# A change to a kernel

A Trainium2 kernel in Tile. Each change is traced through the code before it is run; then its result is given, and at the end why.

## The inputs

From the reference program:

~~~python
D_MODEL = 1024
BATCH = 1
SEQ = 1024
DEPTH = 4
N_MIXERS = 4
EPS = 1e-6
CONV_WIDTH = 1024
CONV_K = 3
FOX_HEADS = 8
FOX_HEAD_DIM = 128
FOX_WIDTH = FOX_HEADS * FOX_HEAD_DIM
Q_BLOCK = 128
GDN_HEADS = 8
GDN_HEAD_DIM = 128
GDN_WIDTH = GDN_HEADS * GDN_HEAD_DIM
GDN_CONV_K = 4
GDN_CHUNK = 64
SWA_HEADS = 16
SWA_KV_HEADS = 4
SWA_GROUP = SWA_HEADS // SWA_KV_HEADS
SWA_HEAD_DIM = 64
SWA_WIDTH = SWA_HEADS * SWA_HEAD_DIM
SWA_KV_WIDTH = SWA_KV_HEADS * SWA_HEAD_DIM
WINDOW = 128
ROPE_THETA = 10000.0
N_CONV_LAYERS = (DEPTH + 3) // 4
N_FOX_LAYERS = (DEPTH + 2) // 4
N_GDN_LAYERS = (DEPTH + 1) // 4
N_SWA_LAYERS = DEPTH // 4
kernel_name = "hybrid_interleaved_mixers"
_drawn_inputs = setup_inputs
def setup_inputs(seed: int = 0) -> dict:
    key = jax.random.key(seed)
    ks = jax.random.split(key, 24)
    f32 = jnp.float32
    D = D_MODEL
    def lin(k, shape):
        return jax.random.normal(k, shape, f32) * (shape[-2] ** -0.5)
    x = jax.random.normal(ks[0], (BATCH, SEQ, D), f32)
    offset = jax.random.randint(ks[1], (BATCH, 1), 0, 1024, dtype=jnp.int32)
    positions = offset + jnp.arange(SEQ, dtype=jnp.int32)[None, :]
    norm_w = 1.0 + 0.1 * jax.random.normal(ks[2], (DEPTH, D), f32)
    final_norm_w = 1.0 + 0.1 * jax.random.normal(ks[3], (D,), f32)
    conv_w_in = lin(ks[4], (N_CONV_LAYERS, D, 4 * CONV_WIDTH))
    conv_w_conv = jax.random.normal(ks[5], (N_CONV_LAYERS, CONV_K, CONV_WIDTH), f32) * (CONV_K ** -0.5)
    conv_w_out = lin(ks[6], (N_CONV_LAYERS, CONV_WIDTH, D))
    fox_w_in = lin(ks[7], (N_FOX_LAYERS, D, 4 * FOX_WIDTH + FOX_HEADS))
    fox_b_f = jax.random.uniform(ks[8], (N_FOX_LAYERS, FOX_HEADS), f32, 1.0, 5.0)
    fox_w_out = lin(ks[9], (N_FOX_LAYERS, FOX_WIDTH, D))
    gdn_w_in = lin(ks[10], (N_GDN_LAYERS, D, 4 * GDN_WIDTH + 2 * GDN_HEADS))
    gdn_w_conv = jax.random.normal(ks[11], (N_GDN_LAYERS, GDN_CONV_K, 3 * GDN_WIDTH), f32) * (GDN_CONV_K ** -0.5)
    gdn_a_log = jnp.log(jax.random.uniform(ks[12], (N_GDN_LAYERS, GDN_HEADS), f32, 1.0, 16.0))
    dt = jnp.exp(jax.random.uniform(ks[13], (N_GDN_LAYERS, GDN_HEADS), f32, math.log(1e-3), math.log(1e-1)))
    gdn_dt_bias = dt + jnp.log(-jnp.expm1(-dt))
    gdn_norm_w = 1.0 + 0.1 * jax.random.normal(ks[14], (N_GDN_LAYERS, GDN_HEAD_DIM), f32)
    gdn_w_out = lin(ks[15], (N_GDN_LAYERS, GDN_WIDTH, D))
    swa_w_in = lin(ks[16], (N_SWA_LAYERS, D, 2 * SWA_WIDTH + 2 * SWA_KV_WIDTH))
    swa_sinks = 0.5 * jax.random.normal(ks[17], (N_SWA_LAYERS, SWA_HEADS), f32)
    swa_w_out = lin(ks[18], (N_SWA_LAYERS, SWA_WIDTH, D))
    return {"x": x, "positions": positions, "norm_w": norm_w, "final_norm_w": final_norm_w,
            "conv_w_in": conv_w_in, "conv_w_conv": conv_w_conv, "conv_w_out": conv_w_out,
            "fox_w_in": fox_w_in, "fox_b_f": fox_b_f, "fox_w_out": fox_w_out,
            "gdn_w_in": gdn_w_in, "gdn_w_conv": gdn_w_conv, "gdn_a_log": gdn_a_log, "gdn_dt_bias": gdn_dt_bias,
            "gdn_norm_w": gdn_norm_w, "gdn_w_out": gdn_w_out,
            "swa_w_in": swa_w_in, "swa_sinks": swa_sinks, "swa_w_out": swa_w_out}
def setup_inputs(seed=0):
    import zlib
    import numpy as np
    out = dict(_drawn_inputs(seed))
    spreads = {}
    factors = {'swa_sinks': 22.402}
    for name, (base, spread) in spreads.items():
        noise = np.random.default_rng([zlib.crc32(name.encode()), seed]).standard_normal(out[name].shape)
        drawn = base * np.exp(spread * noise) if base else spread * noise
        out[name] = __import__('jax').numpy.asarray(drawn.astype(out[name].dtype))
    for name, factor in factors.items():
        out[name] = (out[name] * factor).astype(out[name].dtype)
    return out
~~~

## The kernel

This version passes the check below. Parts that the changes do not touch are left out, as marked.

~~~python
import itertools
import math
from contextlib import ExitStack
import numpy as np
import concourse.bass as bass
import concourse.tile as tile
from concourse import bass_utils, mybir
from concourse.masks import make_identity
from concourse._compat import with_exitstack
F32 = mybir.dt.float32
F32R = mybir.dt.float32r
I32 = mybir.dt.int32
# ... lines 13 to 17 left out
P = 128
D = 1024
S = 1024
NC_ = D // P
NH = 2
HT = S // NH
EPS = 1e-6
WB = 6
NB = 3
# ... lines 27 to 33 left out
class Core:
    def __init__(self, ctx, tc, a):
# ... lines 36 to 40 left out
        self.wp = ec(tc.tile_pool(name="wp", bufs=1))
        self.wk = ec(tc.tile_pool(name="wk", bufs=1))
        self.small = ec(tc.tile_pool(name="small", bufs=2))
# ... lines 44 to 55 left out
        nc.gpsimd.affine_select(out=self.cmask, in_=self.cmask, pattern=[[-1, P]], compare_op=ALU.is_ge,
                                fill=1e30, base=0, channel_multiplier=1)
        self.mhalf = self.const.tile([P, 8], F32, name="mhalf")
        nc.vector.memset(self.mhalf, -0.5)
    def params(self):
# ... lines 61 to 70 left out
        taps = self.tmp("hf", 2)[:96, :P]
# ... lines 72 to 87 left out
    def psum(self, tag, bufs=None):
        n = {"pj": 3, "tr": 2}.get(tag, 1) if bufs is None else bufs
        return self.ps.tile([P, 512], F32, name="ps_" + tag, tag=tag, bufs=n)
    def load_w(self, src, cols=P, eng=None):
        return [self.load_wk(src[j * 512:(j + 1) * 512, :], cols, eng) for j in range(2)]
    def load_wk(self, src, cols, eng=None):
        return self.split_w(self.raw_wk(src, cols), cols, eng)
    def raw_wk(self, src, cols):
        raw = self.wp.tile([P, 4, P], F32, name="wraw", bufs=3)
        self.nc.sync.dma_start(out=raw[:, :, :cols], in_=src.rearrange("(c p) n -> p c n", p=P))
        return raw
    def split_w(self, raw, cols, eng=None):
        nc = self.nc
        hi = self.wp.tile([P, 4, P], F32R, name="whi", bufs=WB)
        lo = self.wp.tile([P, 4, P], F32R, name="wlo", bufs=WB)
        nc.scalar.copy(hi[:, :, :cols], raw[:, :, :cols])
        (eng or nc.gpsimd).tensor_tensor(lo[:, :, :cols], raw[:, :, :cols], hi[:, :, :cols].bitcast(F32), op=ALU.subtract)
        return hi, lo
    def proj(self, w, half, m=P):
        return finish(self.proj_steps(w, half, m))
    def proj_steps(self, w, half, m=P, ps=None, cs=range(NC_)):
        nc = self.nc
        ps = self.psum("pj") if ps is None else ps
        for c in cs:
            hi, lo = w[c // 4]
            hi, lo = hi[:, c % 4, :m], lo[:, c % 4, :m]
# ... lines 114 to 116 left out
            nc.tensor.matmul(ps[:m, :], lo, xhi, start=False, stop=(c == NC_ - 1))
            yield 64
        return ps
    def tmp(self, name, bufs=1):
        return self.wk.tile([P, HT], F32, name=name, tag=name, bufs=bufs)
    def gate2(self, w, c, half):
        finish(self.gate2_steps(w, c, half))
    def gate2_steps(self, w, c, half):
        nc = self.nc
        ps = yield from self.proj_steps(w, half)
        y = self.Y[c][half]
        nc.scalar.activation(y, ps, AF.Tanh, scale=0.5)
        nc.vector.scalar_tensor_tensor(y, y, 1.0, ps, op0=ALU.add, op1=ALU.mult)
    def split_y(self, c, half):
        nc = self.nc
        y = self.Y[c][half]
        nc.scalar.copy(self.hhi[c][half], y)
        nc.vector.tensor_tensor(self.hlo[c][half], y, self.hhi[c][half].bitcast(F32), op=ALU.subtract)
# ... lines 135 to 141 left out
    def rms_rows(self, rs):
        nc = self.nc
        dg = self.tmp("acc").rearrange("p (b k) -> p b k", k=P)
# ... lines 145 to 150 left out
    def norm_half(self, layer, half, rs):
        nc = self.nc
        rb = self.rms_rows(rs)
        for c in range(NC_):
            hf = self.tmp("hf", 2)
            nc.vector.scalar_tensor_tensor(
                hf, self.Y[c][half], self.col("norm_w", layer * NC_ + c), rb, op0=ALU.mult, op1=ALU.mult)
            nc.scalar.copy(self.hhi[c][half], hf)
            eng = nc.gpsimd if c % 2 else nc.vector
            eng.tensor_tensor(self.hlo[c][half], hf, self.hhi[c][half].bitcast(F32), op=ALU.subtract)
    def start(self, layer, wsrc, st):
        nc = self.nc
        x = self.a["x"]
        E = mybir.EngineType
        scratch = itertools.cycle(("t", "cs", "sz"))
        xb, raws = [], []
        for b in range(8):
            xb.append(st.tile([P, D], F32, name="xb", bufs=8))
            n = 2 if b == 3 else 1
            for q in range(n):
                qs = slice(q * D // n, (q + 1) * D // n)
# ... lines 172 to 174 left out
            for i in {3: (0, 1, 2), 7: (3,)}.get(b, ()) if wsrc else ():
                raws.append(self.raw_wk(wsrc[i // 2][i % 2 * 512:(i % 2 + 1) * 512, :], P))
# ... lines 177 to 189 left out
        def arrive(half, c):
# ... lines 191 to 196 left out
            nc.scalar.copy(self.Y[c][half], pts[half][c])
        with self.tc.manual_schedule(engines={E.PE, E.Activation, E.DVE}):
            for half in range(NH):
                ssqs.append(self.small.tile([P, 4, 2], F32, name="ssq"))
            for c, t in enumerate(("sc", "sc", "ov", "pj", "pj", "pj")):
                pts[0][c] = self.psum(t, {"sc": 2}.get(t))
            for b in range(4):
                for q in range(2):
                    stats(0, b, slice(q * 512, (q + 1) * 512), q)
# ... lines 206 to 213 left out
            self.pre = [[self.split_w(raw, P, nc.vector) for raw in raws[:2]]]
            for c in range(1, AHEAD):
                arrive(0, c)
            self.pre.append([self.split_w(raw, P) for raw in raws[2:3]])
            for half in range(NH):
                lows = []
                for c in range(NC_ + 1):
                    if c < NC_:
                        hf = st.tile([P, HT], F32, name=next(scratch), bufs=2)
                        nc.vector.scalar_tensor_tensor(
                            hf, self.Y[c][half], self.col("norm_w", layer * NC_ + c), rb, op0=ALU.mult, op1=ALU.mult)
                        nc.scalar.copy(self.hhi[c][half], hf)
                        arrive(half, c + (2 if half else AHEAD))
                        lows.append((c, hf))
                    if c:
                        e, hf = lows.pop(0)
                        nc.vector.tensor_tensor(self.hlo[e][half], hf, self.hhi[e][half].bitcast(F32), op=ALU.subtract)
                    if half == 0 and c in (1, 2, 3, 4):
                        stats(1, c - 1, slice(0, D), 0)
                    if half == 0 and c == 4:
                        self.pre[1] += [self.split_w(raw, P) for raw in raws[3:]]
# ... lines 235 to 244 left out
    def out_half(self, half, wload, nxt, last):
        nc = self.nc
        acc = self.tmp("acc")
# ... lines 248 to 250 left out
        for fo in range(0 if half else 3):
            w = wload(fo)
            early.append((w, (yield from self.proj_steps(w, half, cs=range(NC_ - 1)))))
        if early:
            yield 0
        for fo in range(NC_):
            xr = self.tmp("xr", 2)
            nc.sync.dma_start(out=xr, in_=self.xd[fo][half])
            if early:
                w, ps = early.pop(0)
                ps = yield from self.proj_steps(w, half, ps=ps, cs=(NC_ - 1,))
            else:
                ps = yield from self.proj_steps(wload(fo), half)
# ... lines 264 to 269 left out
            else:
                sq = self.tmp("hf", 2)
# ... lines 272 to 275 left out
            if last and fo == 4:
                for b in range(4):
                    ots[b] = self.fin.tile([P, D], F32, name="ot", bufs=8)
                    pt = self.out_rows(half, b, 0)
                    if b % 2:
                        nc.scalar.copy(ots[b][:, 0:512], pt)
# ... lines 282 to 310 left out
def layer_conv(k, out):
    nc = k.nc
    w_in = k.a["conv_w_in"][0]
    with k.tc.tile_pool(name="cv", bufs=2) as p:
        k.start(0, [w_in[:, j * 1024:j * 1024 + P] for j in (1, 2)], p)
        for f in range(NC_):
# ... lines 317 to 319 left out
            for n in names:
                c0 = off[n] * 1024 + f * P
                w[n] = k.pre.pop(0) if k.pre else k.load_w(w_in[:, c0:c0 + P])
# ... lines 323 to 325 left out
            def one_c(h):
                ps = k.proj(w["c"], h)
                cs = p.tile([P, HT], F32, name="cs", bufs=2)
                nc.scalar.copy(cs, ps)
# ... lines 330 to 353 left out
            if f == 0:
                t = []
                for h in range(2):
                    t.append(one_v(h, one_c(h)))
# ... lines 358 to 374 left out
def layer_fox(k, out):
    nc = k.nc
    w_in = k.a["fox_w_in"][0]
    sc = 1.0 / math.sqrt(128.0)
    wload = lambda j, hd: k.load_w(w_in[:, j * 1024 + hd * P:j * 1024 + (hd + 1) * P])
    with k.tc.tile_pool(name="fx", bufs=1) as p:
        def keys(w, h):
            ps = yield from k.proj_steps(w, h)
            hi = p.tile([P, HT], F32R, name="khi", bufs=3)
            lo = p.tile([P, HT], F32R, name="klo", bufs=3)
            nc.scalar.copy(hi, ps)
            nc.vector.tensor_tensor(lo, ps, hi.bitcast(F32), op=ALU.subtract)
            return hi, lo
        def queries(w, h):
            ps = yield from k.proj_steps(w, h)
            hi = p.tile([P, HT], F32R, name="qhi", bufs=2)
            lo = p.tile([P, HT], F32R, name="qlo", bufs=2)
            nc.scalar.mul(hi, ps, -sc)
            nc.vector.scalar_tensor_tensor(lo, ps, -sc, hi.bitcast(F32), op0=ALU.mult, op1=ALU.subtract)
            return hi, lo
        def wvalues(hd):
            w = []
            c0 = 2048 + hd * P
            for j in range(4):
                rows = w_in[j * 256:(j + 1) * 256, :].rearrange("(c p) n -> p c n", p=P)
                if hd:
                    raw = k.wp.tile([P, 2, 256], F32, name="wraw", bufs=3)
                    hi = k.wp.tile([P, 2, 256], F32R, name="whi", bufs=WB)
                    lo = k.wp.tile([P, 2, 256], F32R, name="wlo", bufs=WB)
                else:
                    flat = lambda nm, dt, bufs: p.tile([P, 528], dt, name=nm, bufs=bufs).rearrange("p (c n) -> p c n", n=264)
                    raw = p.tile([P, S], F32, name="c_b" if j % 2 else "c_m", bufs=1)[:, :528].rearrange("p (c n) -> p c n", n=264)
                    hi = flat("phi" if j % 2 else "plo", F32R, 2)
                    lo = flat("lg", F32R, 5)
                    nc.sync.dma_start(out=raw[:, :, 256:264], in_=rows[:, :, 4096:4104])
                nc.sync.dma_start(out=raw[:, :, 0:256], in_=rows[:, :, c0:c0 + 256])
                nc.scalar.copy(hi, raw)
                nc.gpsimd.tensor_tensor(lo, raw, hi.bitcast(F32), op=ALU.subtract)
                w.append((hi, lo))
            return w
        def values(w, b, fl):
            n = 256 if fl is None else 264
            ps = k.psum("pj")[:, :n]
            tok = slice((b % 4) * P, (b % 4 + 1) * P)
# ... lines 419 to 425 left out
            lo = p.tile([P, 256], F32R, name="vlo", bufs=10)
            nc.scalar.mul(hi, ps[:, 0:256], 0.5)
            nc.vector.scalar_tensor_tensor(lo, ps[:, 0:256], 0.5, hi.bitcast(F32), op0=ALU.mult, op1=ALU.subtract)
            if fl is not None:
                nc.vector.tensor_copy(fl[:, b, :], ps[:, 256:264])
            return hi, lo
        wk_, wq = wload(1, 0), wload(0, 0)
        ks0 = [(yield from keys(wk_, 0))]
        qs0 = [(yield from queries(wq, 0))]
# ... lines 435 to 441 left out
        nc.gpsimd.affine_select(out=tri, in_=tri, pattern=[[1, P]], compare_op=ALU.is_ge,
                                fill=0.0, base=0, channel_multiplier=-1)
        def gates():
# ... lines 445 to 448 left out
            nc.vector.scalar_tensor_tensor(fl, fl, 0.0, ab, op0=ALU.min, op1=ALU.subtract)
# ... lines 450 to 461 left out
        for hd in range(8):
            if hd == 0:
                ks, qs = ks0, qs0
                wv = wvalues(0)
                ks.append(finish(keys(wk_, 1)))
                qs.append(finish(queries(wq, 1)))
                vs = [values(wv, b, fl) for b in range(8)]
                gates()
            else:
                wk_, wq = wload(1, hd), wload(0, hd)
                ks = [finish(keys(wk_, h)) for h in range(NH)]
# ... lines 473 to 481 left out
            wz = wload(3, hd)
# ... lines 483 to 487 left out
            for j in range(4):
                pq = []
                for i in (2 * j, 2 * j + 1):
                    pq.append(fox_probs(k, p, i, qs, ks, c_b, c_m))
                ov = k.psum("ov")
                qw = 2 * P
                for kk in range(j + 1):
# ... lines 495 to 498 left out
                    for kb in (2 * kk, 2 * kk + 1):
# ... lines 500 to 506 left out
                        offs.append((kb, off, at - off))
                    hi = p.tile([P, 528], F32R, name="phi", bufs=2)
                    lo = p.tile([P, 528], F32R, name="plo", bufs=2)
                    nc.scalar.copy(hi[:, :at], pt[:, :at])
                    nc.vector.tensor_tensor(lo[:, :at], pt[:, :at], hi[:, :at].bitcast(F32), op=ALU.subtract)
                    for kb, off, w in offs:
                        vhi, vlo = vs[kb]
                        ksl = slice((hd % 2) * P, (hd % 2 + 1) * P)
                        o = ov[:, qw - w:qw]
                        nc.tensor.matmul(o, vhi[:, ksl], hi[:, off:off + w], start=(kb == 0), stop=False)
                        nc.tensor.matmul(o, vhi[:, ksl], lo[:, off:off + w], start=False, stop=False)
# ... lines 518 to 522 left out
def fox_probs(k, p, i, qs, ks, c_b, c_m):
    nc = k.nc
    qhi, qlo = qs[i // 4]
    qsl = slice((i % 4) * P, (i % 4 + 1) * P)
# ... lines 527 to 533 left out
    for k0 in range(0, n, HT):
# ... lines 535 to 552 left out
        out.append((lg, w))
    for t, (lg, w) in enumerate(out):
# ... lines 555 to 560 left out
    return [lg for lg, _ in out]
def rope_tables(k, p):
    nc = k.nc
    tabs = [[k.dram.tile([P, HT], F32, name=f"tab{j}_{h}") for h in range(NH)] for j in range(2)]
# ... lines 565 to 592 left out
def layer_swa(k, out):
    nc = k.nc
    w_in = k.a["swa_w_in"][0]
    with k.tc.tile_pool(name="sw", bufs=1) as p:
        tab = [[p.tile([P, HT], F32, name=f"rt{j}_{h}") for h in range(NH)] for j in range(2)]
# ... lines 598 to 605 left out
        nc.gpsimd.affine_select(out=band[:, :P], in_=band[:, :P], pattern=[[1, P]], compare_op=ALU.is_gt,
                                fill=1e30, base=0, channel_multiplier=-1)
        nc.gpsimd.affine_select(out=band[:, P:], in_=band[:, P:], pattern=[[-1, P]], compare_op=ALU.is_ge,
                                fill=1e30, base=0, channel_multiplier=1)
        def rope(w, h, scale):
            ps = yield from k.proj_steps(w, h)
            a = p.tile([P, HT], F32, name="ra", bufs=2)
            if scale == 1.0:
                nc.scalar.copy(a, ps)
# ... lines 615 to 624 left out
        def values(half):
            for b in range(4 * half, 4 * half + 4):
                ps = k.psum("pj")[:, :256]
                tok = slice((b % 4) * P, (b % 4 + 1) * P)
                for c in range(NC_):
                    xhi, xlo = k.hhi[c][half][:, tok], k.hlo[c][half][:, tok]
                    hi, lo = wv[c // 2][0][:, c % 2, :], wv[c // 2][1][:, c % 2, :]
                    nc.tensor.matmul(ps, xhi, hi, start=(c == 0), stop=False)
                    nc.tensor.matmul(ps, xhi, lo, start=False, stop=False)
# ... lines 634 to 636 left out
                nc.vector.scalar_tensor_tensor(vv[b][:, :, 64:128], pv4, 0.5, vv[b][:, :, 0:64].bitcast(F32),
                                               op0=ALU.mult, op1=ALU.subtract)
        def keys(w, h):
            ka[h] = yield from rope(w, h, 1.0)
        def split_keys(m, h):
            a = ka[h]
            kh = [p.tile([P, HT], F32R, name=f"kh{v}_{h}") for v in range(2)]
            kl = p.tile([P, HT], F32R, name=f"kl_{h}")
            for u in range(2):
                src = slice(u * 64, u * 64 + 64)
                for o in range(2):
                    eng = nc.scalar.copy if o else nc.vector.tensor_copy
                    eng(kh[u][o * 64:o * 64 + 64, :], a[src, :])
                nc.vector.tensor_tensor(kl[src, :], a[src, :], kh[u][src, :].bitcast(F32), op=ALU.subtract)
            kk[m, h] = kh, kl
        def queries(w, g, h):
            odd = g // 2 % 2
            a = yield from rope(w, h, -0.125)
            pair = []
            for u in range(2):
                q = p.tile([P, HT], F32R, name="qst", bufs=4)
                src = slice(u * 64, u * 64 + 64)
                hs = slice(odd * 64, odd * 64 + 64)
                ls = slice(64 - odd * 64, 128 - odd * 64)
                nc.scalar.copy(q[hs, :], a[src, :])
                if u == odd:
                    hsrc = q[hs, :]
# ... lines 664 to 667 left out
                nc.vector.tensor_tensor(q[ls, :], a[src, :], hsrc.bitcast(F32), op=ALU.subtract)
                pair.append(q)
            qs[g, h] = pair
        wload = lambda c0: k.load_w(w_in[:, c0:c0 + P])
        ka, kk, qs, wz = {}, {}, {}, {}
        def window(g):
            n = g + 1
            yield from k.gate2_steps(wz[g], g, 1)
            if n == 8:
                return
            yield from queries(wq[n], n, 0)
            if n < 7:
                wq[n + 1] = wload((n + 1) * P)
            yield from queries(wq[n], n, 1)
            if n % 4 == 0:
                wk_ = wload(1024 + n // 4 * P)
                for h in range(NH):
                    yield from keys(wk_, h)
            wz[n] = wload(1536 + n * P)
            yield from k.gate2_steps(wz[n], n, 0)
        wk_ = wload(1024)
        wq = {0: wload(0)}
        for h in range(NH):
            yield from keys(wk_, h)
            split_keys(0, h)
            yield from queries(wq[0], 0, h)
        wv = []
        for j in range(4):
            raw = k.wp.tile([P, 2, 256], F32, name="wraw", bufs=3)
            nc.sync.dma_start(out=raw, in_=w_in[j * 256:(j + 1) * 256, 1280:1536].rearrange("(c p) n -> p c n", p=P))
            hi = k.wp.tile([P, 2, 256], F32R, name="whi", bufs=WB)
            lo = k.wp.tile([P, 2, 256], F32R, name="wlo", bufs=WB)
            nc.scalar.copy(hi, raw)
            nc.gpsimd.tensor_tensor(lo, raw, hi.bitcast(F32), op=ALU.subtract)
            wv.append((hi, lo))
        for h in range(NH):
            values(h)
        wz[0] = wload(1536)
        finish(k.gate2_steps(wz[0], 0, 0))
        wq[1] = wload(P)
        with k.tc.manual_schedule(engines={mybir.EngineType.PE}):
            blks = {}
            def stage(n):
                if n in blks and next(blks[n], None) == "end":
                    del blks[n]
            def slot(fill, units):
                bud[0] += units
                while bud[0] > 0:
                    if fill is out and held[0]:
                        bud[0] = 0
                        return
                    c = next(fill, None)
# ... lines 720 to 724 left out
            for n in range(64 + 4):
                g, i = n // 8, n % 8
                if i == 0 and g < 8:
                    if n:
                        finish(fill)
                    fill, bud[0] = window(g), 0
# ... lines 731 to 735 left out
                for s in range(3):
                    stage(n - (0, 2, 3)[s])
# ... lines 738 to 740 left out
                    if s == 2:
                        stage(n - 4)
# ... lines 743 to 745 left out
                    if g < 7:
                        slot(fill, 2 * 64 if g == 3 else 4 * 64 // 3)
                    elif g == 7:
                        if n * 3 + s < 56 * 3 + 7:
                            k.split_y(n * 3 + s - 56 * 3, 0)
                        if slot(fill, 85):
                            fill = out
# ... lines 753 to 755 left out
def swa_block(k, p, g, i, q, kk, vv, sk, band):
    nc = k.nc
    kv = g // 2
    hs = slice((kv % 2) * 64, (kv % 2) * 64 + 64)
    qsl = slice((i % 4) * P, (i % 4 + 1) * P)
# ... lines 761 to 766 left out
    for kb in kbs:
        if runs and runs[-1][0] == kb // 4:
            runs[-1][2] += P
        else:
            runs.append([kb // 4, (kb % 4) * P, P])
    for u in range(2):
        at = 0
        for h, k0, w in runs:
            kh, kl = kk[g // 4, h]
            nc.tensor.matmul(ps[:, u, at:at + w], q[u][:, qsl], kh[kv % 2][:, k0:k0 + w], start=True, stop=False)
            nc.tensor.matmul(ps[:, u, at:at + w], q[u][hs, qsl], kl[hs, k0:k0 + w], start=False, stop=True)
            at += w
    for u in range(2):
        hd = 2 * g + u
# ... lines 781 to 795 left out
    hi = p.tile([P, HT], F32R, name="phi", bufs=2)
    lo = p.tile([P, HT], F32R, name="plo", bufs=2)
    nc.scalar.copy(hi[:, :2 * n], pt[:, :2 * n])
    nc.vector.tensor_tensor(lo[:, :2 * n], pt[:, :2 * n], hi[:, :2 * n].bitcast(F32), op=ALU.subtract)
    yield
    ov = k.psum("ov")
    for j, kb in enumerate(kbs):
        for x in (hi, lo):
            nc.tensor.matmul(ov[:, :256], vv[kb][:, kv, :], x[:, j * 256:(j + 1) * 256],
                             start=(j == 0 and x is hi), stop=(j == len(kbs) - 1 and x is lo))
    o = p.tile([P, P], F32, name="o", bufs=3)
    nc.scalar.copy(o[0:64, 0:P], ov[64:128, 0:P])
    nc.scalar.copy(o[64:128, 0:P], ov[0:64, P:2 * P])
# ... lines 809 to 814 left out
class Gdn:
    def __init__(self, k, p):
        self.k, self.p = k, p
        nc = self.nc = k.nc
        self.w_in = k.a["gdn_w_in"][0]
        dt = lambda nm: [[k.dram.tile([P, HT], F32, name=f"{nm}{hd}_{h}") for h in range(NH)] for hd in range(8)]
        self.kT_d, self.kd_d, self.E_d = dt("gkT"), dt("gkd"), dt("gE")
        self.LT_d = [[k.dram.tile([4 * 129, P], F32, name=f"gLT{hd}_{h}") for h in range(NH)] for hd in range(8)]
        self.T_d = [[k.dram.tile([P, 32 * 32], F32, name=f"gT{b}_{t}") for t in range(2)] for b in range(2)]
# ... lines 824 to 826 left out
    def gate_setup(self):
        k, p, nc = self.k, self.p, self.nc
        self.wg = k.load_w(self.w_in[:, 4096:4112], 16)
# ... lines 830 to 836 left out
        nc.gpsimd.affine_select(out=self.tri, in_=self.tri, pattern=[[1, P]], compare_op=ALU.is_ge,
                                fill=0.0, base=0, channel_multiplier=-1)
        self.g_d, self.eg_d = (k.dram.tile([8, S], F32, name=n) for n in ("g_d", "eg_d"))
        self.br_d = [[k.dram.tile([1, HT], F32, name=f"gbr{hd}_{h}") for h in range(NH)] for hd in range(8)]
        self.cols = p.tile([P, 4, 8, 8], F32, name="cols")
        self.kg = p.tile([P, 16, 4], F32, name="kg")
        self.egl = p.tile([P, 8, 8], F32, name="egl")
    def gates(self):
        k, p, nc = self.k, self.p, self.nc
        pc, cols = self.pc, self.cols
        lg = []
        for h in range(NH):
            ps = yield from k.proj_steps(self.wg, h, 16)
            lg.append(p.tile([P, HT], F32, name="cv", bufs=2)[0:16])
            nc.scalar.copy(lg[h], ps[0:16, :])
        yield None
        pt = k.psum("tr")
# ... lines 854 to 860 stand in the diff
        beta = cols[:, 0]
        nc.scalar.activation(beta, lt[:, 0:8, :], AF.Tanh, scale=0.5)
        nc.vector.tensor_scalar(beta, beta, 0.5, 0.5, op0=ALU.mult, op1=ALU.add)
        nc.vector.scalar_tensor_tensor(e, x, -1.0, x, op0=ALU.mult, op1=ALU.max)
        nc.scalar.activation(e, e, AF.Exp, scale=-1.0)
        nc.vector.tensor_scalar(wt, e, 1.0, None, op0=ALU.add)
        nc.scalar.activation(q, wt, AF.Ln)
        nc.vector.scalar_tensor_tensor(wt, wt, -1.0, e, op0=ALU.add, op1=ALU.subtract)
        nc.scalar.activation(e, q, AF.Exp, scale=-1.0)
        nc.vector.tensor_tensor(e, e, wt, op=ALU.mult)
        nc.vector.scalar_tensor_tensor(x, x, 0.0, q, op0=ALU.max, op1=ALU.add)
        nc.vector.tensor_tensor(x, x, e, op=ALU.subtract)
# ... lines 873 to 878 left out
        G = tmp[:, 5]
# ... lines 880 to 883 left out
        nc.vector.tensor_tensor(flat(cols[:, 3]), ps[:, 64:128], flat(G), op=ALU.subtract)
# ... lines 885 to 887 left out
        for i, src in enumerate((G, eg)):
            nc.tensor.transpose(ps[0:64, 128 + i * P:128 + (i + 1) * P], flat(src), k.ident)
        for i, dst in enumerate((self.g_d, self.eg_d)):
            row = p.tile([P, P], F32, name="sn", bufs=3)[0:64]
            nc.vector.tensor_copy(row, ps[0:64, 128 + i * P:128 + (i + 1) * P])
            nc.sync.dma_start(out=dst.rearrange("h (b t) -> (h b) t", t=P), in_=row)
        yield None
    def col(self, q, hd, h):
        return self.cols[:, q, hd, h * 4:(h + 1) * 4]
    def colb(self, q, hd, h):
# ... lines 898 to 904 stand in the diff
        cb = p.tile([P, HT + 3], F32, name="cb", bufs=2)
        nc.scalar.copy(cb[:, 3:], ps)
        if h == 0:
            nc.vector.memset(cb[:, 0:3], 0.0)
            self.halo[grp] = p.tile([P, 3], F32, name="halo", bufs=3)
            nc.gpsimd.tensor_copy(self.halo[grp], cb[:, HT:HT + 3])
        else:
            nc.gpsimd.tensor_copy(cb[:, 0:3], self.halo[grp])
        u = p.tile([P, HT], F32, name="cu", bufs=2)
# ... lines 914 to 919 stand in the diff
            self.final = nc.vector.scalar_tensor_tensor(o, o, 1.0, u, op0=ALU.add, op1=ALU.mult)
        else:
            nc.scalar.activation(o, u, AF.Silu)
        return o
    def to_tokens(self, t):
        pt = self.k.psum("tr")
        for c in range(4):
            self.nc.tensor.transpose(pt[:, c * P:(c + 1) * P], t[:, c * P:(c + 1) * P], self.k.ident)
        return pt.rearrange("p (c d) -> p c d", d=P)
    def sumsq(self, pt, name):
        nc, p = self.nc, self.p
        ss = p.tile([P, 4], F32, name=name, bufs=3)
        for c in range(4):
            jk = p.tile([P, P], F32, name="jk", bufs=1)
            nc.scalar.activation(jk, pt[:, c, :], AF.Square, accum_out=ss[:, c:c + 1])
        return ss
    def decay(self, hd, h):
        p, nc = self.p, self.nc
        b4 = lambda t: t.rearrange("p (c d) -> p c d", d=P)
# ... lines 939 to 960 stand in the diff
        nc.gpsimd.tensor_tensor(rk, rk, k.mhalf[:, 0:4], op=ALU.pow)
# ... lines 962 to 984 stand in the diff
            nc.tensor.matmul(pa[:, cs], kr[:, cs], kr[:, cs], start=True, stop=True)
# ... lines 986 to 993 stand in the diff
        if hd % 4 == 0 and h == 0:
            self.U = self.p.tile([P, 32, 32], F32, name="sU", bufs=2)
        at = (hd % 4) * 32 + h * 16
        src = self.LT_d[hd][h]
        diag = bass.AP(tensor=src.tensor, offset=src.offset, ap=[[32 * 129, 16], [P, 32], [1, 32]])
        self.nc.sync.dma_start(out=self.U[at:at + 16], in_=diag)
    def solve(self, b, U):
        p, nc = self.p, self.nc
        T = p.tile([P, 32, 32], F32, name="sT")
# ... lines 1003 to 1005 left out
        for i in range(1, 32):
            step = HT // i
            for n0 in range(0, i, step):
                n1 = min(i, n0 + step)
# ... lines 1010 to 1021 left out
    def advance(self, b, n):
        if b not in self.sol:
            self.sol[b] = self.solve(b, self.U)
        for _ in range(n):
            if next(self.sol[b], 0) == 0:
                break
    def loads(self, hd, h):
        k, p, nc = self.k, self.p, self.nc
        LT = p.tile([P, HT], F32, name="LT", bufs=3)
        nc.sync.dma_start(out=LT.rearrange("p (c i) -> p c i", i=P), in_=self.chunks(self.LT_d[hd][h]))
        TT = p.tile([P, 4, P], F32, name="TT", bufs=NB)
        nc.gpsimd.memset(TT, 0.0)
        T1 = p.tile([P, 4, 64], F32, name="T1", bufs=1)
        nc.gpsimd.memset(T1, 0.0)
        base = (hd % 4) * 32 + h * 16
        for q in range(4):
            qs = slice(32 * q, 32 * q + 32)
            src = [self.T_d[hd // 4][t][base:base + 16, :].rearrange("(c q) (r n) -> q r c n", q=4, n=32)[q] for t in range(2)]
            nc.sync.dma_start(out=TT[qs, :, qs], in_=src[1])
            if q < 3:
                nc.sync.dma_start(out=T1[qs, :, 32:64] if q == 1 else T1[qs, :, 0:32], in_=src[0])
        kT = p.tile([P, HT], F32, name="kT", bufs=NB)
        nc.sync.dma_start(out=kT, in_=self.kT_d[hd][h])
        return LT, TT, T1, kT
    def merge(self, LT, TT, T1):
        k, p, nc = self.k, self.p, self.nc
        LT = LT.rearrange("p (c i) -> p c i", i=P)
        ps = k.psum("pj")
        v32 = lambda a, rows: ps[rows, a:a + 128].rearrange("p (c n) -> p c n", n=32)
        fst = [slice(64 * q, 64 * q + 32) for q in range(2)]
        snd = [slice(64 * q + 32, 64 * q + 64) for q in range(2)]
# ... lines 1053 to 1064 left out
        nc.scalar.copy(T1[snd[0], :, 0:32], v32(128, snd[0]))
        for q in range(2):
            nc.scalar.copy(TT[fst[q], :, snd[q]], v32(128, fst[q]))
        yield 40
        lo, up = slice(0, 64), slice(64, 128)
        v64 = lambda rows: ps[rows, 256:512].rearrange("p (c n) -> p c n", n=64)
        for c in range(4):
            nc.tensor.matmul(v64(up)[:, c, :], LT[lo, c, up], T1[lo, c, :], start=True, stop=True)
# ... lines 1073 to 1075 left out
        for c in range(4):
            nc.tensor.matmul(v64(lo)[:, c, :], Q6[up, c, :], TT[up, c, up], start=True, stop=True)
        nc.scalar.copy(TT[lo, :, up], v64(lo))
        yield 44
    def wload(self, j, hd):
        if hd < 8:
            self.w[j] = self.k.load_w(self.w_in[:, j * 1024 + hd * P:j * 1024 + (hd + 1) * P])
    def prepare(self, hd, h):
        k, p, nc = self.k, self.p, self.nc
        hs = slice(h * HT, (h + 1) * HT)
        LT, TT, T1, kT = self.ahead.pop(0)
        E = p.tile([P, HT], F32, name="LT", bufs=3)
        nc.sync.dma_start(out=E, in_=self.E_d[hd][h])
        eg = p.tile([P, HT], F32, name="LT", bufs=3)
        nc.sync.dma_start(out=eg, in_=self.eg_d[hd:hd + 1, hs].broadcast_to([P, HT]))
        mg = self.merge(LT, TT, T1)
        def mixed(steps, vals, every):
            n = 0
            while True:
                try:
                    yield next(steps)
# ... lines 1097 to 1099 left out
                if n == vals:
                    yield from self.values()
                if every and n % every == 0:
                    yield from itertools.islice(mg, 1)
        first = hd + h == 0
        q = yield from mixed(self.conv_steps(self.w[0], hd, h, "qT", 2), LAG, 0 if first else 2)
        if h:
            self.wload(0, hd + 1)
        if not first:
            yield from mg
        v = yield from mixed(self.conv_steps(self.w[2], 16 + hd, h, "cv", 2), 0, 2)
        yield from mg
        if h:
            self.wload(2, hd + 1)
        nxt = hd * 2 + h + 1
        if nxt < 16:
            self.ahead.append(self.loads(nxt // 2, nxt % 2))
# ... lines 1117 to 1120 left out
        for c in range(4):
            cs = slice(c * P, (c + 1) * P)
            nc.tensor.matmul(pq[:, cs], kT[:, cs], q[:, cs], start=True, stop=True)
            if c % 2:
                yield 43
        QK = p.tile([P, HT], F32, name="QK", bufs=2)
        nc.vector.tensor_tensor(QK, pq, E, op=ALU.mult)
        nc.gpsimd.tensor_tensor(q, q, eg, op=ALU.mult)
        self.vals.append((v, hd, h))
        self.prep[hd, h] = [kT, TT, q, sq, QK]
    def values(self):
        for v, hd, h in self.vals:
            vb = self.p.tile([P, 4, P], F32, name="vb", bufs=2)
            self.nc.vector.tensor_tensor(vb, self.to_tokens(v), self.colb(0, hd, h), op=ALU.mult)
            self.prep[hd, h].append(vb)
            yield 43
        self.vals = []
    def kd_load(self, n):
        if n < 64:
            kd = self.p.tile([P, P], F32, name="kd", bufs=3)
            self.nc.sync.dma_start(out=kd, in_=self.kd_d[n // 8][n // 4 % 2][:, (n % 4) * P:(n % 4 + 1) * P])
            self.kds.append(kd)
    def scan(self, hd, h):
        k, p, nc = self.k, self.p, self.nc
        kT, TT, qd, sq, QK, vb = self.prep.pop((hd, h))
# ... lines 1146 to 1148 left out
        for c in range(4):
            cs = slice(c * P, (c + 1) * P)
            n = h * 4 + c
            self.kd_load(hd * 8 + n + 2)
            kd = self.kds.pop(0)
# ... lines 1154 to 1156 left out
            else:
                nc.tensor.matmul(ps[:, 0:P], kT[:, cs], st, start=True, stop=True)
                r = p.tile([P, P], F32, name="r", bufs=2)
                nc.vector.scalar_tensor_tensor(r, ps[:, 0:P], self.kg[:, hd * 2 + h, c:c + 1], vb[:, c, :],
# ... lines 1161 to 1165 left out
            with k.tc.issue_after(ins.ins):
                self.advance(1, 1)
            yield
            sn = None
            if n < 7:
# ... lines 1171 to 1177 left out
                with k.tc.issue_after(ins.ins):
                    self.advance(1, 1)
            late.append((c, st, vn))
            if c == 0:
                if self.tail:
                    yield from self.tail()
                ov = k.psum("ov")
            else:
                for e, s0, v0 in late:
                    es = slice(e * P, (e + 1) * P)
                    if s0 is not None:
                        nc.tensor.matmul(ov[:, es], qd[:, es], s0, start=True, stop=False)
                    nc.tensor.matmul(ov[:, es], QK[:, es], v0, start=(s0 is None), stop=True)
                for e, _, _ in late:
                    es = slice(e * P, (e + 1) * P)
# ... lines 1193 to 1200 left out
        os_ = p.tile([P, 4, P], F32, name="os", bufs=1)
        nc.vector.tensor_tensor(os_, ov.rearrange("p (c d) -> p c d", d=P), so.unsqueeze(2).broadcast_to([P, 4, P]),
                                op=ALU.mult)
        def tail():
            pt = self.to_tokens(os_.rearrange("p c d -> p (c d)"))
            y = k.Y[hd][h]
            nc.vector.scalar_tensor_tensor(y, pt.rearrange("p c d -> p (c d)"), self.won, y, op0=ALU.mult, op1=ALU.mult)
            if hd == 7:
                k.split_y(7, h)
            yield
        self.tail = tail
FILL = 1300
# ... lines 1213 to 1244 stand in the diff
                take(other, 1)
            take(half, 1)
            take(other, 1)
            gts = g.gates()
# ... lines 1249 to 1297 stand in the diff
            for i in range(16):
                while len(g.prep.get((i // 2, i % 2), ())) < 6:
                    next(fill)
                for j, _ in enumerate(g.scan(i // 2, i % 2)):
                    if i == 14 and j < 7:
                        k.split_y(j, 0)
                    while done < FILL // HOPS:
                        c = next(fill)
                        done += c
# ... lines 1307 to 1309 left out
            for _ in range(3):
                next(out)
# ... lines 1312 to 1315 left out
W_OUT = {0: "conv_w_out", 1: "fox_w_out", 2: "gdn_w_out", 3: "swa_w_out"}
LAYERS = {0: layer_conv, 1: layer_fox, 2: layer_gdn, 3: layer_swa}
@with_exitstack
def hybrid(ctx, tc, layers, *aps):
# ... lines 1320 to 1330 left out
    for i, l in enumerate(layers):
        last = i == len(layers) - 1
        wload = lambda fo, l=l: k.load_w(a[W_OUT[l]][0, :, fo * P:(fo + 1) * P])
        outs.append([k.out_half(half, wload, None if last else layers[i + 1], last) for half in range(NH)])
        body.append(LAYERS[l](k, outs[i][0]))
    for i, (first, second) in enumerate(outs):
        finish(body[i])
        if i == len(layers) - 1:
            k.fin = ctx.enter_context(tc.tile_pool(name="fin", bufs=1))
            body.append(iter(()))
        with tc.manual_schedule(engines={mybir.EngineType.PE}):
            for steps, other in ((first, second), (second, body[i + 1])):
                for c in steps:
                    for _ in range(-c):
                        next(other, None)
# ... lines 1346 to 1355 left out
def kernel(**inputs):
    import concourse.bacc as _bacc
    from concourse.bass_utils import run_bass_kernel_spmd as _run
    nc = _bacc.Bacc("TRN2", target_bir_lowering=False, num_devices=1)
    arrays, args = {}, []
    for name in _INS:
        arr = np.ascontiguousarray(inputs[name])
        arrays[f"in_{name}_dram"] = arr
        args.append(nc.dram_tensor(f"in_{name}_dram", arr.shape, mybir.dt.from_np(arr.dtype), kind="ExternalInput").ap())
    cols = rope_cols()
    arrays["rope_cols_dram"] = cols
    args.append(nc.dram_tensor("rope_cols_dram", cols.shape, F32, kind="ExternalInput").ap())
    for i, (shape, dtype) in enumerate(_OUTS):
        args.append(nc.dram_tensor(f"out_{i}_dram", shape, mybir.dt.from_np(np.dtype(dtype)), kind="ExternalOutput").ap())
# ... lines 1370 to 1373 left out
~~~

## The check

Each version is built for the chip and then run in the instruction-level simulator with its race detector on. The run must end, and the outputs must be finite and agree with the reference within bounds. A version can fail by a data race, a semaphore race, a deadlock, NaN or inf, wrong values, a read of memory that it has not written, or a refusal by the build. The simulator fills memory that was never written with NaN and refuses most reads of bytes that still belong to an earlier tile. Tile gives a tile its slot at its first write; tiles of one tag take their slots in the order in which the code first writes them, while other ready work may be reordered; a deadlock over slots is found when the kernel is built. The race detector takes semaphore waits and drains, with what follows from them, as order. Queue order serves between TensorE's matmuls and transposes, except in the row-tile case below; on another engine it does not order a compute instruction's write after an earlier compute instruction's read, whatever the distance. It also counts as data races, when nothing orders them, two engines on one PSUM bank and 32-partition quadrant, reads included; two matmuls from different row tiles of one tiling mode into one bank and quadrant; and two Pool instructions in which different Q7 cores both read or both write the same 16 partitions, the cores being counted from each operand's start partition. A wait on an engine's compute instruction covers its earlier compute instructions. Most reads of SBUF or PSUM bytes last written under another tensor's name are refused, padding included.

## Change 1, to the kernel above

~~~diff
--- before.py
+++ after.py
@@ -854,7 +854,7 @@
         for b in range(8):
             nc.tensor.transpose(pt[:, b * 16:(b + 1) * 16], lg[b // 4][:, (b % 4) * P:(b % 4 + 1) * P], k.ident[:16, :16])
         lt = pt[:, 0:P].rearrange("p (b a) -> p a b", a=16)
-        tmp = p.tile([P, 8, 8, 8], F32, name="QK", bufs=2)
+        tmp = p.tile([P, 8, 8, 8], F32, name="qT", bufs=2)
         x, e, wt, q, eg = (tmp[:, i] for i in range(5))
         par = lambda i: pc[:, i, :].unsqueeze(2).broadcast_to([P, 8, 8])
         nc.vector.tensor_tensor(x, lt[:, 8:16, :], par(0), op=ALU.add)
@@ -898,7 +898,7 @@
         return self.col(q, hd, h).unsqueeze(2).broadcast_to([P, 4, P])
     def conv(self, w, grp, h, name, bufs):
         return finish(self.conv_steps(w, grp, h, name, bufs))
-    def conv_steps(self, w, grp, h, name, bufs):
+    def conv_steps(self, w, grp, h, name, bufs, cut=False):
         k, p, nc = self.k, self.p, self.nc
         ps = yield from k.proj_steps(w, h)
         tap = lambda j: k.taps[:, j * 24 + grp:j * 24 + grp + 1]
@@ -914,6 +914,8 @@
         nc.scalar.mul(u, ps, tap(3))
         for j, eng in ((2, nc.vector), (1, nc.vector), (0, nc.vector)):
             eng.scalar_tensor_tensor(u, cb[:, j:j + HT], tap(j), u, op0=ALU.mult, op1=ALU.add)
+        if cut:
+            yield None
         o = p.tile([P, HT], F32, name=name, bufs=bufs)
         if 8 <= grp < 16:
             nc.scalar.activation(o, u, AF.Tanh)
@@ -939,22 +941,22 @@
         hs = slice(h * HT, (h + 1) * HT)
         E = p.tile([P, HT], F32, name="TT", bufs=NB)
         nc.sync.dma_start(out=E, in_=self.g_d[hd:hd + 1, hs].broadcast_to([P, HT]))
+        yield
         nc.gpsimd.affine_select(out=b4(E), in_=b4(E), pattern=[[0, 4], [1, P]], compare_op=ALU.is_ge,
                                 fill=-1e30, base=0, channel_multiplier=-1)
         yield
         for c in range(4):
             cs = slice(c * P, (c + 1) * P)
             nc.scalar.activation(E[:, cs], E[:, cs], AF.Exp, bias=self.col(1, hd, h)[:, c:c + 1])
-        self.E.append(E)
+        self.E[hd, h] = E
         yield
     def keys(self, hd, h, w):
         k, p, nc = self.k, self.p, self.nc
         b4 = lambda t: t.rearrange("p (c d) -> p c d", d=P)
-        hs = slice(h * HT, (h + 1) * HT)
-        kr = yield from self.conv_steps(w, 8 + hd, h, "kT", NB)
+        kr = yield from self.conv_steps(w, 8 + hd, h, "kT", NB, cut=True)
+        yield
         nc.sync.dma_start(out=self.kT_d[hd][h], in_=kr)
-        yield None
-        E = self.E.pop(0)
+        yield
         pt = self.to_tokens(kr)
         rk = self.sumsq(pt, "rk")
         nc.vector.tensor_scalar(rk, rk, EPS, None, op0=ALU.add)
@@ -962,23 +964,27 @@
         kq = p.tile([P, 4, 4], F32, name="kq", bufs=3)
         nc.vector.tensor_tensor(kq, self.cols[:, :, hd, h * 4:(h + 1) * 4],
                                 rk.unsqueeze(1).broadcast_to([P, 4, 4]), op=ALU.mult)
-        nc.gpsimd.tensor_copy(self.kg[:, hd * 2 + h, :], kq[:, 2, :])
+        yield
         kd = p.tile([P, 4, P], F32, name="vb", bufs=2)
         for c in range(4):
             nc.scalar.mul(kd[:, c, :], pt[:, c, :], kq[:, 3, c:c + 1])
         nc.sync.dma_start(out=self.kd_d[hd][h], in_=kd)
+        nc.gpsimd.tensor_copy(self.kg[:, hd * 2 + h, :], kq[:, 2, :])
+        E = self.E.pop((hd, h))
         nc.gpsimd.tensor_tensor(b4(E), b4(E), rk.unsqueeze(2).broadcast_to([P, 4, P]), op=ALU.mult)
         nc.sync.dma_start(out=self.E_d[hd][h], in_=E)
-        yield None
+        yield
         pb = k.psum("ov")
         nc.tensor.transpose(pb[0:4, 0:P], kq[:, 0, :], k.ident)
         row = p.tile([P, P], F32, name="sn", bufs=3)[0:4]
         nc.scalar.copy(row, pb[0:4, 0:P])
         nc.sync.dma_start(out=self.br_d[hd][h].rearrange("o (c t) -> (o c) t", t=P), in_=row)
+        yield
         br = p.tile([P, HT], F32, name="qT", bufs=2)
         nc.sync.dma_start(out=br, in_=self.br_d[hd][h].broadcast_to([P, HT]))
+        yield
         nc.gpsimd.tensor_tensor(br, br, E, op=ALU.mult)
-        yield None
+        yield
         pa = k.psum("sc", 2)
         for c in range(4):
             cs = slice(c * P, (c + 1) * P)
@@ -986,8 +992,9 @@
         LT = p.tile([P, HT], F32, name="LT", bufs=3)
         nc.vector.tensor_tensor(LT, pa, br, op=ALU.mult)
         nc.sync.dma_start(out=self.chunks(self.LT_d[hd][h]), in_=LT.rearrange("p (c i) -> p c i", i=P))
+        yield
         self.blocks(hd, h)
-        yield None
+        yield
     def chunks(self, t):
         return bass.AP(tensor=t.tensor, offset=t.offset, ap=[[P, P], [P * 129, 4], [1, P]])
     def blocks(self, hd, h):
@@ -1213,32 +1220,51 @@
 HOPS = 13
 ZF = 5
 LAG = 5
+MAN = {mybir.EngineType.PE, mybir.EngineType.Activation, mybir.EngineType.DVE, mybir.EngineType.Pool, mybir.EngineType.SP}
 def layer_gdn(k, out):
     with k.tc.tile_pool(name="gd", bufs=1) as p:
         g = Gdn(k, p)
-        g.E = []
+        g.E = {}
         g.prep, g.kds, g.ahead, g.w, g.vals, g.tail, g.sol = {}, [], [], {}, [], None, {}
         run = lambda it: [None for _ in it]
         zs = {}
-        def zload(c):
-            if c < 8:
-                g.wload(3, c)
-                zs[c] = g.w[3]
+        none = iter(())
+        def zraw(c, j):
+            raw = p.tile([P, 4, P], F32, name="os")
+            k.nc.sync.dma_start(out=raw, in_=g.w_in[j * 512:(j + 1) * 512, 3 * 1024 + c * P:3 * 1024 + (c + 1) * P]
+                                .rearrange("(c p) n -> p c n", p=P))
+            return raw
+        def zsplit(c, raw):
+            hi = p.tile([P, 4, P], F32R, name="cv", bufs=2)
+            lo = p.tile([P, 4, P], F32R, name="QK", bufs=2)
+            k.nc.scalar.copy(hi, raw)
+            k.nc.gpsimd.tensor_tensor(lo, raw, hi.bitcast(F32), op=ALU.subtract)
+            zs.setdefault(c, []).append((hi, lo))
         def gate(c, h):
-            if h:
-                zload(c + 1)
-            yield from k.gate2_steps(zs[c], c, h)
-        zload(0)
-        zload(1)
+            load = h and c < 7
+            if load:
+                raw = zraw(c + 1, 0)
+            for i, u in enumerate(k.gate2_steps(zs[c], c, h)):
+                yield u
+                if load and i % 4 == 3:
+                    zsplit(c + 1, raw)
+                    if i == 3:
+                        raw = zraw(c + 1, 1)
+        for c in range(2):
+            zs[c] = k.load_w(g.w_in[:, 3 * 1024 + c * P:3 * 1024 + (c + 1) * P])
         yield from gate(0, 0)
         half = gate(1, 0)
         for _ in range(2):
             yield next(half)
         g.gate_setup()
-        with k.tc.manual_schedule(engines={mybir.EngineType.PE}):
-            def take(it, n):
-                for _ in range(n):
-                    next(it, None)
+        E_ = mybir.EngineType
+        def take(it, n=1):
+            for _ in range(n):
+                next(it, None)
+        stages = {}
+        def stage(n, count=1):
+            take(stages.get(n, none), count)
+        with k.tc.manual_schedule(engines={E_.PE}):
             other = k.gate2_steps(zs[0], 0, 1)
             for _ in range(8):
                 take(half, 1)
@@ -1249,49 +1275,66 @@
             take(gts, 17)
             zfill = itertools.chain(gate(1, 1), *(gate(c, h) for c in range(2, 8) for h in range(NH)))
             g.wload(1, 0)
-            stages = {}
-            def stage(n):
-                if n in stages:
-                    take(stages[n], 1)
             fill = itertools.chain(*(g.prepare(i // 2, i % 2) for i in range(16)),
                                    itertools.islice(out, 6), g.values(), out)
-            for n in range(18):
-                if n < 16:
-                    hd, h = n // 2, n % 2
-                    cur = g.keys(hd, h, g.w[1])
-                    if h:
-                        g.wload(1, hd + 1)
-                    stages[n] = cur
-                else:
-                    cur = zfill if n == 16 else fill
-                dec = g.decay(n // 2, n % 2) if n < 16 else iter(())
-                if n:
-                    take(dec, 1)
-                take(cur, 5)
-                if n == 0:
-                    take(gts, 1)
-                if n:
-                    take(dec, 1)
-                stage(n - 1)
-                take(cur, 4 if n < 16 else 3)
-                take(zfill if n < 17 else fill, ZF)
-                if n == 0:
-                    take(zfill, 5)
-                    take(gts, 1)
-                    take(zfill, 3)
-                    take(gts, 1)
-                    take(dec, 2)
-                stage(n - 2)
-                stage(n - 1)
-                if 9 <= n < 15:
-                    g.advance(0, 12)
-                if n == 14:
-                    g.wload(0, 0)
-                if n == 15:
-                    g.wload(2, 0)
-                    g.ahead.append(g.loads(0, 0))
-                    for j in range(2):
-                        g.kd_load(j)
+            stages[0] = g.keys(0, 0, g.w[1])
+            stage(0, 5)
+            take(gts)
+            stage(0, 4)
+            take(zfill, ZF + 5)
+            take(gts)
+            take(zfill, 3)
+            take(gts)
+            stage(0)
+            for _ in g.decay(0, 0):
+                pass
+        def step(n):
+            hd, h = n // 2, n % 2
+            dec = g.decay(hd, h) if n < 16 else none
+            if n < 16:
+                cur = stages[n] = g.keys(hd, h, g.w[1])
+            else:
+                cur = zfill if n == 16 else fill
+            stage(n - 2)
+            stage(n - 3)
+            take(dec)
+            if n < 15 and h:
+                wraw = kraw.pop(0)
+                g.w[1] = [k.split_w(r, P) for r in wraw]
+            if 10 <= n < 16:
+                g.advance(0, 8)
+            take(cur, 5)
+            stage(n - 1)
+            take(dec)
+            stage(n - 1)
+            take(cur, 4 if n < 16 else 3)
+            stage(n - 2)
+            stage(n - 1)
+            if n < 14 and not h:
+                kraw.append([k.raw_wk(g.w_in[j * 512:(j + 1) * 512, 1024 + (hd + 1) * P:1024 + (hd + 2) * P], P) for j in range(2)])
+            take(zfill if n < 17 else fill, ZF)
+            take(dec)
+            if n < 16:
+                take(cur)
+            if 10 <= n < 16:
+                g.advance(0, 4)
+            stage(n - 2)
+            stage(n - 1)
+            if n == 14:
+                g.wload(0, 0)
+            if n == 15:
+                g.wload(2, 0)
+        kraw = [[k.raw_wk(g.w_in[j * 512:(j + 1) * 512, 1024 + P:1024 + 2 * P], P) for j in range(2)]]
+        with k.tc.manual_schedule(engines=MAN):
+            for n in range(1, 16):
+                step(n)
+        with k.tc.manual_schedule(engines={E_.PE}):
+            g.ahead.append(g.loads(0, 0))
+            for j in range(2):
+                g.kd_load(j)
+            step(16)
+            step(17)
+            stage(15)
             take(zfill, 30)
             g.advance(1, 24)
             done = 0
~~~

### Trace

1. Hunks in order.
 - `gates`: `tmp` moves from tag "QK" to "qT" (both bufs=2, 2 KiB).
 - `conv_steps`: new `cut` flag, one yield between `u` and `o`.
 - `decay`: extra yield after the DMA, and `self.E` becomes a dict keyed `(hd, h)`.
 - `keys`: more yields, the `kg` copy and the E pop move later, and `blocks` follows its own yield.
 - `layer_gdn`: gate weights for c≥2 use "os" (1), "cv" (2) and "QK" (2) instead of wraw/whi/wlo. Key weights are prefetched through `kraw`. The loop becomes `step(n)`, with steps 1..15 under a manual schedule of PE, Activation, DVE, Pool and SP. `loads(0,0)` and `kd_load` move after step 15.

2. Stage counts of `keys`. Takes 1-8 emit the projection; 9 emits cb and u; 10 kr; 11 the kT store; 12 to_tokens, rk, kq; 13 kd and E·rk; 14 pb and row; 15 the br load; 16 br·E; 17 pa and LT; 18 `blocks`. Step n makes 5+4+1 = 10 takes of key n. Step n+1 calls `stage(n-1)` four times (11-14). Step n+2 calls `stage(n-2)` three times (15-17: start, middle, end). Step n+3 calls `stage(n-3)` once (18). Key 0 gets 5+4+1 = 10 takes before the loop. Key 15 gets 11-14 in step 16, 15-17 in step 17, and the closing `stage(15)` is 18. Every `blocks` runs.

3. Is E present when popped? `decay` has three yields and step n makes three `take(dec)`, so `self.E[hd, h] = E` runs in step n. The pop is take 13, in step n+1. `decay(0,0)` is run out before the loop. Closed by `self.E.pop((hd, h))` coming a step later.

4. Slots under full program order. With all five queues in program order, a tag can block for ever if a new first write precedes, in the code, the last reader of the tile whose slot it needs.
 - TT (NB=3): E_n is first written in step n and last read at take 16, mid step n+2. E_{n+3} comes in step n+3, so at most three live. After step 15, E14 and E15 live and `loads(0,0)` takes the third.
 - kT (3): kr_n is written at the end of step n and last read at take 17, the end of step n+2. At that end n, n+1 and n+2 live: three. `loads` joins kr14 and kr15: three.
 - qT (2): br lives within one step. `tmp` is in the gates, finished before the loop. In step 17 br15 plus the q of `prepare(0,0)` make two.
 - cu and cb: u spans takes 9-10 of one step with no other conv between.
 - rk, kq: rk spans takes 12-13 and kq 12-14, inside one step.
 - vb, sn, "tr", "ov", "sc": one tile in use per key at a time.
 - "pj" (3): one for the key and one for zfill.

 No overflow here.

5. LT (3). In steps 1..15 each key has one LT, read by its store. In step 17 the `loads` LT and the E and eg of `prepare(0,0)` occupy three slots when key 15's LT is written at take 17. Is that a cycle? Step 17 is in the PE-only block. The DVE write of LT15 needs a release, for instance from `nc.tensor.matmul(v64(up)[:, c, :], LT[lo, c, up], ...)`. That matmul is later on PE but needs only `loads` data, not LT15. PE does not wait on LT15 before it, because `pa(15)` needs only kr and an "sc" bank, and DVE may run other ready work first. The printed lines show no cycle.

6. Gate weights. `gate(c,1)` calls `zsplit` after the fourth yield (i=3) and the eighth (i=7). `hi, lo = w[c // 4]` means pair 0 is read in chunks 0-3 and pair 1 in chunks 4-7, so at i=3 all of pair 0's matmuls are traced, and at i=7 all of pair 1's. Thus the new hi and lo take slots whose readers are earlier in the code. With "os" at one slot, the second `zraw` follows `zsplit`'s two readers of the first. For c=1 the old pairs are in whi/wlo, so "cv" and "QK" need only be free of `lg`.

7. Is `lg` finished? Both `lg` tiles hold "cv". `take(gts, 17)` stops at the yield before the transposes: 8+8 projection yields plus one. After `stage(0, 5)`, `take(gts)` traces the transposes, and only then does `take(zfill, ZF + 5)` reach `zsplit`. "QK" is no longer held by `tmp`. Closed in the code's order.

8. Do "cv" and "QK" collide with `prepare`? zfill has 8+96 = 104 yields. It gets 13 before the loop, 16×5 = 80 over steps 1..16, and 8 more as `cur` in step 16: 101. Meanwhile step 17 takes 13 of fill: eight for q, then v's yields 1 and 2, one merge step, and v's 3 and 4. The v tile under "cv" is unwritten at that point. `take(zfill, 30)` then drains zfill before fill continues, so the last readers of `zs[7]` are traced before v and QK. "os" in `scan` is later still. Closed by `take(zfill, 30)`.

9. Key weights. Initial `kraw` has hd 1. Pops fall at n=1,3,...,13 (seven); appends at n=2,...,12 (six) plus the initial one: seven. Step 13 splits hd 7, used in steps 14 and 15. `cur` is built with the old `g.w[1]` before the split replaces it. wraw: two raws out of three. whi (WB=6): before the loop zs0, zs1, wg and hd 0 have been allocated. `gate(1,1)` passes its eight chunks within the first 13 zfill takes, so zs1 is released when step 1 splits. Afterwards the old and new key weights need four. `wload(0,0)` at n=14 makes four live; `wload(2,0)` comes after key 15's projection. No shortage.

10. Solve. `advance(0, ...)` first runs in step 10, after `stage(7)`, which is key 7's take 18, so all eight blocks of batch 0 are in U. Key 8's blocks replace `self.U` in step 11, after `solve(0, self.U)` was created. The count is 6×(8+4) = 72, equal to the former 6×12. The solve body is partly left out. `loads(0,0)` comes after the last call. Batch 1 starts by `g.advance(1, 24)`, after `stage(15)`.

11. Operands and order. `zsplit` copies on ACT to F32R and subtracts on Pool, both in SBUF, shapes [P,4,P]. No Pool operand is in PSUM and start partitions are 0. The moved `kg` copy, kT store and E product are tile accesses that Tile orders by itself. kq is written at take 12 and still read at 14. No scratch write precedes an unordered read.

12. Weighing. No fault stands. The riskiest access is the gate weights written into "cv"/"QK" while the previous weights are in use, closed by `if load and i % 4 == 3:` falling after the chunks that read the pair. Next is the five-engine program order, where TT and kT reach exactly three of three. What remains is the left-out body of `solve` and its tags. The forecast is that the kernel builds, ends and agrees with the reference.

Verdict before the run: it passes the check (chance of passing: 85 in 100).

### Result

The version passed the check.

## Why change 1 passed

A near version read memory that it had not written, or went out of bounds:

~~~text
RuntimeError: Attempt to read data for sbuf tensor sU_9973 (id: 1477) accessed memory that's potentially conflicting with
  - vhi_7578 (line 425, id: 1105)
~~~

From that version to this one:

~~~diff
--- before.py
+++ after.py
@@ -1302,5 +1302,5 @@
                 wraw = kraw.pop(0)
                 g.w[1] = [k.split_w(r, P) for r in wraw]
-            if 9 <= n < 15:
+            if 10 <= n < 16:
                 g.advance(0, 8)
             take(cur, 5)
@@ -1317,5 +1317,5 @@
             if n < 16:
                 take(cur)
-            if 9 <= n < 15:
+            if 10 <= n < 16:
                 g.advance(0, 4)
             stage(n - 2)
~~~

The easiest place to break was the first read of `self.U`. Batch 0's tile is filled in eight pieces by `self.nc.sync.dma_start(out=self.U[at:at + 16], in_=diag)`. Key 7 (hd 3, h 1) fills partitions 112 to 127.

In the old pipeline key 7's `blocks` came at its twelfth take, in step 9, before `advance`. The new `keys` needs 18 takes: ten in step n, four in step n+1, three in step n+2 and the last from `stage(n - 3)`. Key 7's `blocks` is therefore issued in step 10.

The passing code runs `stage(n - 3)` right after the opening `stage(n - 2)` of that step and only later reaches `if 10 <= n < 16:` before `g.advance(0, 8)`, so all 128 partitions have a writer before `solve` reads them. Tile then orders the read behind those DMAs.

The near version kept `if 9 <= n < 15:`. In step 9 key 7 reaches only takes 15 to 17, so `solve` started with partitions 112 to 127 unwritten. Its message names `sU_9973` as the tensor read and `vhi_7578`, a tile of the earlier fox layer, as the owner of those bytes.

The deciding rule: Tile orders a read only behind writes already traced, and, by the message and the stated check, most reads of bytes last written under another name are refused, this one among them.

On a chip. No chip run of this version is shown, and a pass in the simulator leaves that open.

The trace in hindsight. The forecast was right. Step 10 decided it: `advance(0, ...)` "first runs in step 10, after `stage(7)`, which is key 7's take 18". Step 2's take counts, which support it, recount correctly. 

Step 12 ranked the gate weights in "cv" and "QK" as the riskiest access and did not name the partly filled `U`, although step 10 had closed it. Steps 4 and 5 on slot order and step 8 on the interleaving with `merge` rest partly on left-out lines, as does the `solve` body in step 10. The pass settles, for the checker, the doubts about "LT" slots and about `solve` finishing in time.

To carry over. When a generator's stages are split and spread over more loop steps, recount at which step each producer's last piece is issued, and move the start of any consumer that reads the whole tile accordingly.
